# A change to a kernel

A Trainium2 kernel in raw Bass. Each change is traced through the code before it is run; then its result is given, and at the end why.

## The inputs

From the reference program:

~~~python
D_MODEL = 1024
BATCH = 1
SEQ = 512
DEPTH = 1
HEAD_DIM = 64
N_ATTN_HEADS = 8
N_HGRN_HEADS = 8
ATTN_WIDTH = N_ATTN_HEADS * HEAD_DIM
HGRN_WIDTH = N_HGRN_HEADS * HEAD_DIM
MIX_WIDTH = ATTN_WIDTH + HGRN_WIDTH
IN_PROJ_WIDTH = 3 * ATTN_WIDTH + 4 * HGRN_WIDTH
DILATED_CONFIGS = ((128, 1), (512, 4), (2048, 16))
ATTN_BLOCK = 128
HGRN_CHUNK = 32
N_GROUPS = 4
EXPERTS_PER_GROUP = 8
N_EXPERTS = N_GROUPS * EXPERTS_PER_GROUP
EXPERT_TOP_K = 2
D_EXPERT = 512
MOE_BLOCK = 128
EPS = 1e-6
DEPTH_2 = 2
GRID_W = 64
CTX_LEN = 256
N_EVEN = (DEPTH_2 + 1) // 2
N_ODD = DEPTH_2 // 2
D_FF = 4 * D_MODEL
N_MOD = 6
F32 = jnp.float32
MLA_HEADS = 8
MLA_NOPE = 64
MLA_ROPE = 32
MLA_V = 64
MLA_QK = MLA_NOPE + MLA_ROPE
MLA_Q_RANK = 3 * D_MODEL // 8
MLA_KV_RANK = D_MODEL // 4
ROPE_THETA = 10000.0
Q_BLOCK = 128
GLA_HEADS = 4
GLA_DK = 64
GLA_DV = 128
GLA_GATE_RANK = 16
GLA_GATE_NORM = 16.0
GLA_CHUNK = 64
GDN_HEADS = 8
GDN_DK = 64
GDN_DV = 128
GDN_CONV = 3
GDN_CHUNK = 64
def setup_inputs(seed=0):
    out = dict(first_inputs(seed))
    for name, value in second_inputs(seed + 1).items():
        if name != "x":
            out[name + "_2"] = value
    return out
def setup_inputs(seed=0):
    import zlib
    import numpy as np
    out = dict(_drawn_inputs(seed))
    spreads = {}
    factors = {'b_group': 4.838,
     'b_router': 4.939,
     'norm1_w_2': 2.678,
     'mla_q_norm_2': 8.0,
     'mla_w_uq_2': 3.189,
     'mla_kv_norm_2': 8.0,
     'gla_gate_bias_2': 8.0,
     'gla_o_norm_2': 7.632,
     'gdn_o_norm_2': 27.261,
     'norm2_w_2': 5.972}
    for name, (base, spread) in spreads.items():
        noise = np.random.default_rng([zlib.crc32(name.encode()), seed]).standard_normal(out[name].shape)
        drawn = base * np.exp(spread * noise) if base else spread * noise
        out[name] = jnp.asarray(drawn.astype(out[name].dtype))
    for name, factor in factors.items():
        out[name] = (out[name] * factor).astype(out[name].dtype)
    return out
~~~

## The kernel

This version passes the check below. Parts that the changes do not touch are left out, as marked.

~~~python
from contextlib import ExitStack
import numpy as np
import concourse.bass as bass
from concourse import mybir
class Parts:
    pass
P = 128
D = 1024
KT = D // P
S = 512
CTX = 256
TT = S + CTX
BANK = 512
EPS = 1e-6
HEADS = 8
# ... lines 16 to 50 left out
    mult = ((dist >= 0) & (dist <= 128)) * 1.0 + ((dist >= 0) & (dist % 4 == 0)) + ((dist >= 0) & (dist % 16 == 0))
# ... lines 52 to 84 left out
def setup(nc, ctx, d):
    E = Parts()
    E.nc, E.d = nc, d
    E.ps = ctx.enter_context(nc.psum_tensor("ps", [P, 8 * BANK], FP))
    E.bank = lambda b, w=BANK, p=P: E.ps[0:p, b * BANK:b * BANK + w]
    E.hT = ctx.enter_context(nc.sbuf_tensor("hT", [P, KT, TT], FP))
    E.aT = ctx.enter_context(nc.sbuf_tensor("aT", [P, KT, TT], FP))
    E.vcol = ctx.enter_context(nc.sbuf_tensor("vcol", [P, 256], FP))
    E.base = ctx.enter_context(nc.sbuf_tensor("base", [P, 3 * P + 32], FP))
    E.ident, E.ones, E.blk64 = (E.base[:, i * P:(i + 1) * P] for i in range(3))
    E.fold = E.base[:, 3 * P:3 * P + 32]
    E.mod = ctx.enter_context(nc.sbuf_tensor("mod", [P, 2, 6 * KT, 2], FP))
    E.nw = ctx.enter_context(nc.sbuf_tensor("norm_weights", [P, 2, 2, KT, 2], FP))
    E.v = lambda name, i: E.vcol[:, VEC_AT[name] + i:VEC_AT[name] + i + 1]
    def sem(name):
        return nc.alloc_semaphore(name=name)
# ... lines 101 to 106 stand in the diff
    base_in, vec_in, ctx_in, x_in = sem("base_loaded"), sem("vec_loaded"), sem("ctx_loaded"), [sem(f"x_loaded{t}") for t in range(4)]
    vec_turned, x_turned, x_act, x_dve, ctx_turned, squared, rooted, diagonal = (sem(f"open_{x}") for x in (
        "vec_turned", "x_turned", "x_act", "x_dve", "ctx_turned", "squared", "rooted", "diagonal"))
    with ExitStack() as c:
        sb = lambda n, s: c.enter_context(nc.sbuf_tensor(n, s, FP))
        vrow, xr, cr, sq = sb("vec_rows", [P, 2, P]), sb("x_rows", [P, 4, D]), sb("ctx_rows", [P, 2, D]), sb("x_squares", [P, 4, D])
        total, rstd, diag = sb("x_total", [P, 4]), sb("x_rstd", [P, 4]), sb("x_diag", [P, 4, P])
# ... lines 114 to 176 left out
def ring_of(E, c, name, ws, slots=2, at_once=True, room=None, early=0):
# ... lines 178 to 183 left out
    def fetch(sp):
        for j, w in enumerate(ws[0:slots]):
            at = early if j == 0 else 0
            if at:
                sp.dma_start(G.tile(j, w)[:, :, 0:at], w[:, :, 0:at]).then_inc(G.early, 16)
            sp.dma_start(G.tile(j, w)[:, :, at:], w[:, :, at:]).then_inc(G.loaded[j], 16)
# ... lines 190 to 196 left out
class Squares:
    def __init__(self, E, name, T):
        self.E, self.T = E, T
        self.squared, self.added = E.sem(f"{name}_squared"), E.sem(f"{name}_squares_added")
    @staticmethod
    def square_of(E, n, T):
        return E.aT[:, 5 + n % 2, 0:T]
    @staticmethod
    def sum_of(E, T):
        return E.aT[:, KT - 1, 0:T]
    def square(self, act, n):
        if n >= 2:
            act.wait_ge(self.added, max(1, n - 2))
# ... lines 210 to 222 stand in the diff
        self.segs = [(0, S)] + ([(S, T)] if T > S else [])
        self.high, self.low = sb("x_high"), sb("x_low")
# ... lines 225 to 240 stand in the diff
        for k in range(KT):
            act.wait_ge(self.scaled, len(self.segs) * (k + 1))
            for s, (a, b) in enumerate(self.segs):
                act.activation(self.high[:, k, a:b], self.E.aT[:, k, a:b], ACT.Identity, bias=self.shift(k, s)).then_inc(self.x_high, 1)
    def lows(self, dve):
        E, rstd, ns = self.E, Squares.sum_of(self.E, self.T), len(self.segs)
        def scale(k):
            for s, (a, b) in enumerate(self.segs):
# ... lines 249 to 252 left out
        for k in range(KT):
            if k + 1 < KT:
                scale(k + 1)
            for s, (a, b) in enumerate(self.segs):
                dve.wait_ge(self.x_high, ns * k + s + 1)
                last = dve.scalar_tensor_tensor(out=self.low[:, k, a:b], in0=E.aT[:, k, a:b], scalar=self.shift(k, s),
# ... lines 259 to 264 stand in the diff
        pass
    def highs(self, act):
# ... lines 267 to 269 left out
    def lows(self, dve):
        E = self.E
# ... lines 272 to 275 left out
        for k in range(KT):
            if k + 1 < KT:
                scale(k + 1)
# ... lines 279 to 284 stand in the diff
        (self.copied, self.ctx_rooted, self.ctx_scaled, self.ctx_high, self.logged, self.squared_root, self.first_root, self.ratio,
         self.second_log, self.second_root, self.joint, self.weighed, self.whole, self.latent_out) = (E.sem(f"{name}_{x}") for x in (
             "copied", "ctx_rooted", "ctx_scaled", "ctx_high", "logged", "squared_root", "first_root", "ratio", "second_log",
             "second_root", "joint", "weighed", "whole", "latent_out"))
        at = lambda k: E.aT[:, k, 0:S]
        self.sums_out, self.log, self.inverse, self.mean, self.root2 = at(5), at(6), at(4), at(3), at(2)
        self.both, self.ctx_root = at(7), E.aT[:, 7, S:TT]
    def sums(self, pe):
        E = self.E
        pe.wait_ge(self.copied, 1)
        for row, bank in ((0, 4), (64, 5)):
            last = pe.matmul(E.bank(bank), E.ones[row:row + 1, :], self.sums_out[row:row + 1, :], start=True, stop=True)
        last.then_inc(self.summed, 1)
    def root(self, act):
        E = self.E
        act.activation(self.sums_out, E.bank(6), ACT.Copy).then_inc(self.copied, 1)
        act.activation(self.ctx_root, E.bank(7, CTX), ACT.Ln, scale=1.0 / D, bias=EPS).then_inc(self.ctx_rooted, 1)
        act.wait_ge(self.ctx_rooted, 1)
        act.activation(self.ctx_root, self.ctx_root, ACT.Exp, scale=-0.5).then_inc(self.ctx_rooted, 1)
        act.wait_ge(self.summed, 1)
        act.activation(self.log, E.bank(4), ACT.Ln, scale=1.0 / D, bias=EPS).then_inc(self.logged, 1)
        act.wait_ge(self.logged, 1)
        act.activation(self.inverse, self.log, ACT.Exp, scale=-1.0).then_inc(self.squared_root, 1)
        act.activation(self.roots, self.log, ACT.Exp, scale=-0.5).then_inc(self.first_root, 1)
        act.wait_ge(self.ratio, 1)
        act.activation(self.root2, self.mean, ACT.Ln, scale=1.0 / D, bias=EPS).then_inc(self.second_log, 1)
        act.wait_ge(self.second_log, 1)
        act.activation(self.root2, self.root2, ACT.Exp, scale=-0.5).then_inc(self.second_root, 1)
# ... lines 313 to 317 left out
        E = self.E
# ... lines 319 to 321 left out
        E = self.E
# ... lines 323 to 337 left out
        E = self.E
# ... lines 339 to 356 left out
        E = self.E
# ... lines 358 to 366 left out
def gemm(E, name, jobs, banks=8, split=None, ahead=None, normed=None, squares=None, then_fetch=None, then=None, stream=None):
    nc, sem = E.nc, E.sem
    full = sem(f"{name}_bank_full")
    ends, at = [], 0
# ... lines 371 to 373 left out
    freed = {"act": sem(f"{name}_act_freed"), "dve": sem(f"{name}_dve_freed")}
    units = [(j, u) for j, job in enumerate(jobs) for u in job["units"]]
    count, freed_at = {"act": 0, "dve": 0}, []
    for _, (_, who, _, _) in units:
# ... lines 378 to 380 left out
    for u, (j, (_, _, _, part)) in enumerate(units):
# ... lines 382 to 388 left out
    with ExitStack() as c:
# ... lines 390 to 415 left out
        def _(sp):
# ... lines 417 to 421 left out
            for j, job in enumerate(jobs):
# ... lines 423 to 428 left out
                if "second" in job:
                    sp.dma_start(tile(j)[:, :, 0:job["w"].shape[2]], job["w"]).then_inc(loaded[j % slots], 16)
                    at, more = job["second"]
                    sp.dma_start(tile(j)[:, :, at:at + more.shape[2]], more).then_inc(loaded[j % slots], 16)
# ... lines 433 to 437 left out
        def _(pe):
# ... lines 439 to 444 stand in the diff
                    last = pe.matmul(E.bank(u % banks, t1 - t0, m), w[:, panel_of[u] % parts, k, 0:m], xp[:, k, t0:t1],
                                     start=(k == 0 and i == 0), stop=(k == kt - 1 and i == 2))
                return last
            if normed:
# ... lines 449 to 456 left out
            for u, (j, (mms, _, _, part)) in enumerate(units):
# ... lines 458 to 462 left out
                if u >= banks:
                    who, n = freed_at[u - banks]
                    pe.wait_ge(freed[who], n)
                if part and part[0] == TURNED:
                    for of in part[1]:
                        for who, n in taken(of):
                            pe.wait_ge(freed[who], n)
# ... lines 470 to 475 left out
                else:
                    first = panel < 0
# ... lines 478 to 480 left out
                    for k in range(kt):
                        if first:
                            pe.wait_ge(x_low, k + 1)
                        last = parts_of(u, k)
# ... lines 485 to 490 stand in the diff
                    eng.activation(xh[:, k, :], x[:, k, 0:T], ACT.Copy).then_inc(x_high, 1)
# ... lines 492 to 567 left out
def feature_unit(E, x, n0, m, t0, t1, who, ev, kt=KT):
# ... lines 569 to 571 left out
def token_unit(E, x, t0, n, who, ev, kt=KT, pick=None):
# ... lines 573 to 584 left out
def norm(E, name, src, dst, kt, width, T, scale, shift=None, segs=None):
    nc, sem = E.nc, E.sem
    segs = segs or [(0, T)]
    parts = [(0, min(T, BANK))] + ([(BANK, T)] if T > BANK else [])
    squared, summed, rooted, scaled = (sem(f"{name}_{x}") for x in ("squared", "summed", "rooted", "scaled"))
# ... lines 590 to 620 left out
def gated_norm(E, name, o, dst, tiles, T, width, summer, scale, gate, gate_T=None):
    nc, sem = E.nc, E.sem
    squared, summed, rooted, scaled = (sem(f"{name}_{x}") for x in ("squared", "summed", "rooted", "scaled"))
# ... lines 624 to 660 left out
    turned, act_out, dve_out = (E.sem(f"{name}_{x}") for x in ("turned", "act_out", "dve_out"))
# ... lines 662 to 682 left out
N_MOD, D_FF = 6, 4 * D
# ... lines 684 to 688 left out
        nc, sem = E.nc, E.sem
        self.E = E
# ... lines 691 to 734 left out
        E, b0 = self.E, VEC_AT["ada_b_2"] + 48 * layer
# ... lines 736 to 746 left out
    nc, d, sem = E.nc, E.d, E.sem
    hT, aT = E.hT, E.aT
# ... lines 749 to 754 left out
        H.f, H.i, H.gate, H.key = (later[:, i // 2, 4 * S * (i % 2):4 * S * (i % 2 + 1)].rearrange("p (n t) -> p n t", n=4) for i in range(4))
# ... lines 756 to 760 left out
        normed = NormedOpening(E, ahead, "n1", S, lambda k, s: E.v("norm1_g", k), None)
# ... lines 762 to 802 left out
def resid_gemm(E, name, w, x, T, gate, squares=None, then_fetch=None, then=None, ahead=None):
    segs = [(0, S)] + ([(S, T)] if T > S else [])
# ... lines 805 to 811 left out
    gemm(E, name, [dict(w=kn(w[:, g * 512:(g + 1) * 512]),
                        units=[feature_unit(E, x, n * P, P, a, b, "dve", ev(4 * g + n, s, a, b))
                               for n in range(4) for s, (a, b) in enumerate(segs)]) for g in range(2)],
         split=(x, KT, T), squares=squares, then_fetch=then_fetch, then=then, ahead=ahead)
def dilated(E, qT, kT, V, H, stream):
    nc, d, sem = E.nc, E.d, E.sem
    C, NC = 32, S // 32
    units = [(j, i) for j in range(4) for i in range(4)]
# ... lines 820 to 827 left out
        bias, reset = sb("dil_bias", [P, HEADS, 512]), sb("hg_reset", [P, S])
# ... lines 829 to 999 left out
def hgrn(E, qkv, H, stream, project):
    nc, d, sem = E.nc, E.d, E.sem
    C, NC = 32, S // 32
    aT = E.aT
# ... lines 1004 to 1007 left out
    with ExitStack() as c:
        sb = lambda nm, s: c.enter_context(nc.sbuf_tensor(nm, s, FP))
        mask, dS, decx, AT = sb("hg_mask", [P, P]), sb("hg_dS", [P, 64, NC]), sb("hg_decx", [P, 64, NC]), sb("hg_AT", [P, 2, 2, S])
        sq, rstd, asq, arstd = sb("hg_sq", [P, 2, S]), sb("hg_rstd", [P, 2, S]), sb("dil_sq", [P, 4, S]), sb("dil_rstd", [P, S])
# ... lines 1012 to 1017 left out
        with nc.Block() as block:
# ... lines 1019 to 1028 left out
            def _(pe):
# ... lines 1030 to 1044 left out
                def gain(j):
# ... lines 1046 to 1050 left out
                    for ch in range(NC):
                        t, r = ch // 4, ch % 4
                        for h2 in range(2):
                            col, at = (2 * j + h2) * 64, r * BANK + 64 * t
# ... lines 1055 to 1121 left out
                outputs(3)
                modulate()
# ... lines 1124 to 1129 stand in the diff
                def copy_keys(j):
                    act.wait_ge(turned, j + 1)
# ... lines 1132 to 1139 left out
                def take(j):
# ... lines 1141 to 1145 left out
                    act.activation(sq[:, j % 2, :], oT[:, j, :], ACT.Square).then_inc(squared, 1)
                def root(j):
# ... lines 1148 to 1150 left out
                    act.activation(rstd[:, j % 2, :], E.bank(j % 2), ACT.Ln, scale=1.0 / 64, bias=EPS).then_inc(rooted, 1)
# ... lines 1152 to 1221 left out
N_EXP, N_GRP, D_EXP = 32, 4, 512
# ... lines 1223 to 1235 left out
def route(E, R):
    nc, d, sem = E.nc, E.d, E.sem
    with ExitStack() as c:
# ... lines 1239 to 1247 left out
        summed, rooted, scaled, logits, biased, by_token, v, a, ranked, counted, turned, rest, high, low, eye_out = (
            sem(f"route_{x}") for x in ("summed", "rooted", "scaled", "logits", "biased", "by_token", "dve", "act", "ranked", "counted",
                                        "turned", "rest", "high", "low", "eye_out"))
        rstd = Squares.sum_of(E, S)
        units = [(t, half) for half in range(2) for t in range(4)]
        bank_of = lambda u: (2, 3, 4, 5, 7)[u % 5]
        piece = lambda half: slice(half * P // 2, (half + 1) * P // 2)
        with nc.Block() as block:
            @block.sync
            def _(sp):
# ... lines 1258 to 1265 stand in the diff
                    if u >= 5:
                        pe.wait_ge(low, u - 4)
                    for i in range(4):
                        last = pe.matmul(E.bank(bank_of(u))[:, i * P:(i + 1) * P], E.aT[:, 4 * half + i, t * P:(t + 1) * P], E.ident,
                                         start=(i == 0), stop=False, skip_group_check=True)
                    last.then_inc(turned, 1)
                def less_high(u):
                    t, half = units[u]
                    pe.wait_ge(high, u + 1)
                    pe.matmul(E.bank(bank_of(u)).rearrange("p (f k) -> p f k", k=KT), eye[:], by_pieces(R.xh[:, t, :], KT)[:, piece(half), :],
                              start=False, stop=True, skip_group_check=True).then_inc(rest, 1)
# ... lines 1277 to 1297 left out
                pe.matmul(E.bank(0, P), R.before[:], rows, start=True, stop=False, skip_group_check=True)
                for i in range(1, 4):
                    last = pe.matmul(E.bank(0, P)[:, 32 * i:], E.ones, rows[:, 0:32 * (4 - i)], start=False, stop=(i == 3), skip_group_check=True)
                last.then_inc(ranked, 1)
                pe.wait_ge(v, 61)
                pe.matmul(E.bank(1, 32), E.ones, of_all[:], start=True, stop=True).then_inc(counted, 1)
            @block.scalar
# ... lines 1305 to 1311 stand in the diff
                def negative_high(u):
                    t, half = units[u]
# ... lines 1314 to 1412 left out
def experts(E, R):
    nc, d, sem = E.nc, E.d, E.sem
    FT = D_EXP // P
    FR = mybir.dt.float32r
    with ExitStack() as c:
# ... lines 1418 to 1421 left out
        sg, hid, hidT = sb("e_silu", [P, D_EXP]), sb("e_hid", [P, D_EXP]), sb("e_hidT", [P, FT, P])
# ... lines 1423 to 1625 left out
        last_in, last_out, squared, square_in = (sem(f"exp_last_{n}") for n in ("scattered", "added", "squared", "square_in"))
# ... lines 1627 to 1659 left out
    nc, d, sem = E.nc, E.d, E.sem
# ... lines 1661 to 1663 left out
        R.wr, R.bias, R.iota, R.before, R.slot = sb("r_w", [P, KT, 36]), sb("r_bias", [36, 1]), sb("r_iota", [P, 8]), sb("r_before", [P, P]), \
# ... lines 1665 to 1667 left out
        R.in_g, R.in_u, R.in_d, R.route_in = (sem(f"exp_{n}_loaded") for n in ("gate", "up", "down", "route"))
# ... lines 1669 to 1673 left out
        R.gate, R.key = sb("r_gate", [P, 4, N_EXP]), sb("r_key", [P, 4, N_EXP])
# ... lines 1675 to 1678 left out
def first_block(E):
    with ExitStack() as c:
        room = c.enter_context(E.nc.sbuf_tensor("ring", [P, 2, KT * 512], FP))
# ... lines 1682 to 1685 left out
MW = 256
CHUNKS = 4
def mlp_weight(E, layer, g):
    CW, ST = D_FF // CHUNKS, D_FF // CHUNKS // MW
    w1, w2 = E.d["mlp_w1_2"][layer], E.d["mlp_w2_2"][layer]
    chunk, st = g // (2 * ST), g % (2 * ST)
# ... lines 1692 to 1729 left out
def output_and_mlp(E, c, layer, T, w, ring, ahead, fetch, follow=None):
    with ExitStack() as c1:
        W = WeightParts(E, c1, f"mlp{layer}", ring)
        with ExitStack() as c2:
            if len(ahead.places) < 2:
                ahead.places.append(c2.enter_context(E.nc.sbuf_tensor(f"wout{layer + 2}_room", [P, 2, KT * MW], FP)))
# ... lines 1736 to 1741 left out
def odd_layer(E, c, ring):
    w = E.d["gdn_w_out_2"][0]
    room = c.enter_context(E.nc.sbuf_tensor("odd_room", [P, 2, KT * 256], FP))
# ... lines 1745 to 1755 left out
def mlp(E, layer, T, W, end, ring, next_weights):
    nc, d, sem = E.nc, E.d, E.sem
    name = f"mlp{layer}"
    segs = [(0, S)] + ([(S, T)] if T > S else [])
    ns = len(segs)
    CW = D_FF // CHUNKS
    HT, ST, NT = CW // P, CW // MW, MW // P
    STEPS = 2 * ST * CHUNKS
    U = NT * ns
    unit = [(n, s, a, b) for n in range(NT) for s, (a, b) in enumerate(segs)]
    weight = lambda g: mlp_weight(E, layer, g)
    with ExitStack() as c:
        sb = lambda n, s, dt=FP: c.enter_context(nc.sbuf_tensor(f"{name}_{n}", s, dt))
        wh, wl, w_high, w_low = W.high, W.low, W.w_high, W.w_low
        normed = Normed(E, c, name, T, lambda k, s: E.nw[:, layer, 1, k, s:s + 1], lambda k, s: E.mod[:, layer, 24 + k, s:s + 1])
# ... lines 1771 to 1773 left out
        (full, relus, squares, h_high, h_low, added) = (sem(f"{name}_{x}") for x in (
            "full", "relu", "squared", "h_high", "h_low", "added"))
        bank = lambda st, n, s, w: E.bank(4 * (st % 2) + 2 * n + s, w)
        with nc.Block() as block:
            @block.gpsimd
            def _(pool):
                end.add(pool)
            @block.sync
            def _(sp):
# ... lines 1783 to 1785 left out
                for i, w in enumerate(next_weights):
                    sp.wait_ge(w_low, STEPS - 1 + i)
                    sp.dma_start(ring.tile(i, w), w).then_inc(ring.loaded[i], 16)
# ... lines 1789 to 1794 stand in the diff
                        high, low = (xh, xl) if up else (hh, hl)
                        pe.wait_ge(w_low, 2 * ST * chunk + st + 1)
                        if st == 0:
                            for u in range(U):
                                pe.wait_ge(added, U * (ST * chunk + 2) + u + 1)
                            for k in range(KT):
                                pe.wait_ge(x_low, k + 1)
                                for n, s, a, b in unit:
                                    for p, (w, x) in enumerate(((wh, high), (wh, low), (wl, high))):
                                        last = pe.matmul(bank(st, n, s, b - a), w[:, st % 2, k, n * P:(n + 1) * P], x[:, k, a:b],
# ... lines 1805 to 1808 left out
                        for u, (n, s, a, b) in enumerate(unit):
                            if up == (i >= 2):
                                pe.wait_ge(relus, U * (ST * chunk + (i - 2) % ST) + u + 1)
                            else:
                                pe.wait_ge(added, U * (ST * chunk + i + 2) + u + 1)
                            for k in range(KT):
                                if u == 0 and i == 0:
                                    pe.wait_ge(h_low, NT + HT * chunk + k + 1)
                                for p, (w, x) in enumerate(((wh, high), (wh, low), (wl, high))):
# ... lines 1818 to 1823 stand in the diff
                act.sem_inc(h_high, NT)
                normed.root(act)
                normed.highs(act)
                def steps(chunk, last_st):
                    for st in range(2 * ST):
                        done = U * (2 * ST * chunk + st)
                        if st < ST:
                            tiles = NT * (ST * chunk + st)
                            for u, (n, s, a, b) in enumerate(unit):
                                act.wait_ge(full, done + u + 1)
                                if s == 0:
                                    act.wait_ge(squares, tiles + n + 1)
                                    act.wait_ge(h_high, tiles + n + 1)
                                act.activation(r[:, n, a:b], bank(st, n, s, b - a), ACT.Relu).then_inc(relus, 1)
                            for n in range(NT):
                                act.wait_ge(relus, ns * (tiles + n + 1))
                                act.activation(hh[:, NT * st + n, :], r[:, n, :], ACT.Square).then_inc(h_high, 1)
                        else:
                            act.wait_ge(full, done + U)
# ... lines 1843 to 1883 left out
def even_mixer(E, ring, project):
    nc, d, sem = E.nc, E.d, E.sem
    w = d["even_w_in_2"][0]
    aT = E.aT
    segs = [(0, S), (S, TT)]
    with ExitStack() as c:
# ... lines 1890 to 1897 left out
        X.loaded, X.count = sem("even_loaded"), 80
# ... lines 1899 to 1906 left out
        ws = [kn(w[:, a:b]) for a, b in ((0, 384), (384, 640), (1184, 1440), (1440, 1696), (672, 928), (928, 1184), (1696, 1952), (1952, 2208), (2208, 2240))]
# ... lines 1908 to 1910 left out
        normed = NormedTwice(E, ahead, "even", lambda k, s: E.nw[:, 0, 0, k, s:s + 1], lambda k, s: E.mod[:, 0, k, s:s + 1], kpe[:, 0:S])
# ... lines 1912 to 1940 left out
def mla_units(E, qh, kh, V, project):
    nc, sem = E.nc, E.sem
    units = [(j, i, h2, 0 if i < 4 else S) for j in range(4) for i in range(6) for h2 in range(2)]
    n = len(units)
    scored, maxed, exped, inverted, divided, turned, evac_a, evac_v, summed, latent_out, ctx_out = (sem(f"mla_{x}") for x in (
        "scored", "maxed", "exped", "inverted", "divided", "turned", "evac_act", "evac_dve", "summed", "latent_out", "ctx_out"))
    with ExitStack() as c:
# ... lines 1948 to 1952 left out
        with nc.Block() as block:
# ... lines 1954 to 1957 left out
            def _(pe):
# ... lines 1959 to 1975 left out
                def outputs(w):
# ... lines 1977 to 1982 left out
                    for k in range(K):
                        for h2 in range(2):
                            h = 2 * j + h2
                            last = pe.matmul(E.ps[64 * h2:64 * h2 + 64, 6 * BANK + i * P:6 * BANK + (i + 1) * P],
                                             V[:, k0 // P + k, h * 64:(h + 1) * 64], pT[:, w % 2, h2, k * P:(k + 1) * P],
                                             start=(k == 0), stop=(k == K - 1), skip_group_check=True)
                    last.then_inc(summed, 1)
                for t in range(n + 5):
                    if t < n:
                        scores(t)
                    if 3 <= t <= n + 2:
# ... lines 1994 to 1999 stand in the diff
                    act.wait_ge(maxed, u + 1)
                    if u >= 3:
                        act.wait_ge(turned, u - 2)
                    act.activation(pr[:, u % 3, 0:length(u)], score(u, length(u)), ACT.Exp, bias=neg[:, u:u + 1],
# ... lines 2004 to 2010 left out
                def store(w):
# ... lines 2012 to 2015 left out
                    if i == 5:
                        act.wait_ge(summed, w + 1)
                        act.activation(E.aT[:, j, S:TT], E.bank(7, CTX), ACT.Copy).then_inc(ctx_out, 1)
# ... lines 2019 to 2056 left out
QK = 96
def step_of(z, ch):
    return (ch + 4 if ch < 8 else ch - 8) if z == 0 else 11 - ch
def gla_and_queries(E, X, cq, ckv, gq, gk, gv, gg, glow, qh, V, gate_dram):
    nc, d, sem = E.nc, E.d, E.sem
# ... lines 2062 to 2064 left out
    segs = [(0, S), (S, TT)]
    own = E.aT[:].rearrange("p k t -> p (k t)")
    St = own.rearrange("p (q s v) -> p q s v", q=4, v=P)
    sq, rstd = lambda n: E.aT[:, n, :], lambda n: E.aT[:, 5 + n, :]
# ... lines 2069 to 2382 left out
    nc, d, sem = E.nc, E.d, E.sem
    segs = [(0, S), (S, TT)]
    sq, rstd, dst = (lambda k: E.aT[:, 6 + k % 2, :]), (lambda k: E.aT[:, k, :]), (lambda k: E.aT[:, 4 + k, :])
    wide = lambda k: E.ps[:, 2 * (k % 2) * BANK:2 * (k % 2) * BANK + TT]
    units = [(h, a, b) for h in range(HEADS) for a, b in segs]
# ... lines 2388 to 2391 left out
        gated, gate_in, loaded, squared, summed, logged, rooted, scaled, unit, unit_out, swapped, partner, owned, done = (sem(f"kag_{n}") for n in (
            "gated", "gate_in", "loaded", "squared", "summed", "logged", "rooted", "scaled", "unit", "unit_out", "swapped", "partner", "own", "done"))
# ... lines 2394 to 2501 left out
def odd_mixer(E, ring, conv_room, project):
    nc, d, sem = E.nc, E.d, E.sem
    w = d["gdn_w_in_2"][0]
    gate_dram = nc.dram_tensor("gdn_gate", [P, KT, S], FP).ap()
    with ExitStack() as c:
# ... lines 2507 to 2514 left out
        gate, ab = room[:, 0:KT * S].rearrange("p (k t) -> p k t", k=KT), room[0:32, KT * S:KT * S + TT]
# ... lines 2516 to 2519 left out
        normed = Normed(E, c2, "odd", TT, lambda k, s: E.nw[:, 1, 0, k, s:s + 1], lambda k, s: E.mod[:, 1, k, s:s + 1])
        conv = ring_of(E, c2, "conv", [conv_weight(w, g) for g in range(2)], at_once=False, room=conv_room)
        silu = lambda dst: act_copy(dst, ACT.Silu)
        ws = odd_weights(E)
# ... lines 2524 to 2530 left out
        G.S = own[:, NCH * 256:NCH * 256 + 2048].rearrange("p (i n) -> p i n", i=2)
# ... lines 2532 to 2541 left out
        self.E, self.U, self.eye, self.loaded = E, U, eye, E.sem("delta_cst")
# ... lines 2543 to 2550 left out
class ChunkGates:
# ... lines 2552 to 2619 left out
    def inputs(self, dve):
# ... lines 2621 to 2623 left out
        for z in range(2):
            ins = dve.tensor_tensor(self.x.rearrange("p s (z n) -> p s z n", z=2)[:, :, z], self.raw[:, :, z, 0, :],
# ... lines 2626 to 2650 left out
def short_conv(E, w, q, k, vc, xh, xl, ring, own, gates, constants):
# ... lines 2652 to 2656 left out
    squared, summed, rooted, used, turned, keys_out = (sem(f"l2_{x}") for x in ("squared", "summed", "rooted", "used", "turned", "keys_out"))
    loaded, ring = ring.loaded, ring.ring[:].rearrange("p s (k n) -> p s k n", k=KT)
    with ExitStack() as c:
# ... lines 2660 to 2666 left out
        with nc.Block() as block:
# ... lines 2668 to 2675 left out
            def _(pe):
                def turn_keys(m, bank):
# ... lines 2678 to 2683 stand in the diff
                        pe.wait_ge(padded, n - 2)
                    for half, (a, b) in enumerate(((0, S), (S, TT)) if n >= 4 else ((0, S),)):
# ... lines 2686 to 2694 left out
                    if AHEAD <= n < AHEAD + 8:
                        e, T = n - AHEAD, items[n - AHEAD][1]
                        pe.wait_ge(squared, e + 1)
# ... lines 2698 to 2824 left out
def delta(E, G, O, room, more, gate_dram, project, constants):
    nc, d, sem = E.nc, E.d, E.sem
    with ExitStack() as c:
        sb = lambda n, s: c.enter_context(nc.sbuf_tensor(n, s, FP))
        U, eye, lev, cst_in = constants.U, constants.eye, constants.lev.rearrange("p l (z n) -> p l z n", z=2), constants.loaded
        squares = E.hT[:, :, S + P:TT]
        vn, ss = sb("gdn_vn", [P, 1024]), sb("gdn_squares", [P, 32])
        gate = G.vt[:].rearrange("p c h n -> p (c h n)")[:, 0:KT * S].rearrange("p (k t) -> p k t", t=S)
        names = ("E", "EB", "N", "N0", "N1", "N2", "Tt", "T", "M", "Tb", "LU", "EM", "eg", "qd", "qk", "KG", "ke", "Wt")
        B = []
        for p in range(2):
            b = {}
            for i, n in enumerate(names):
                at = 6 * p + i
                spare = 512 * (4 * p + i - 6)
# ... lines 2840 to 2851 left out
        piece = lambda u, r, b, at, half: E.ps[64 * half:64 * half + 64, (2 * (u % 2) + b) * BANK + 256 * r + 64 * at:
                                               (2 * (u % 2) + b) * BANK + 256 * r + 64 * at + 64]
        pieces = lambda u, r, b, at: E.ps[:, (2 * (u % 2) + b) * BANK + 256 * r + 64 * at:(2 * (u % 2) + b) * BANK + 256 * r + 64 * at + 64]
        state = lambda b, at, half, kind: E.ps[64 * half:64 * half + 64, (4 + 2 * kind + b) * BANK + P * at:(4 + 2 * kind + b) * BANK + P * at + P]
        rows = lambda t, half: t[64 * half:64 * half + 64]
        both = lambda t: t.rearrange("p (b n) -> p b n", b=2)
        lat = lambda u: u >= 4
        two = lambda n: [sem(f"delta_{n}{i}") for i in range(2)]
# ... lines 2860 to 2868 stand in the diff
        def after(eng, s_, u, i=1, per=1):
            if u >= 0:
# ... lines 2871 to 2875 left out
        def norm_by(eng, s, c_):
            at = 8 * (s - 8) + 4 * c_
            o = O[:, complete(s)[c_]].rearrange("p a n -> p (a n)").rearrange("p (i n) -> p i n", n=P)
            return eng.tensor_tensor(o, o, ss[:, at:at + 4].unsqueeze(2).to_broadcast([P, 4, P]), ALU.mult)
        with nc.Block() as block:
            @block.sync
            def _(sp):
                project.fetch(sp, 0)
                sp.wait_ge(uu, STEPS)
                sp.dma_start(G.vt[:].rearrange("p c h n -> p (c h n)")[:, 0:KT * S], gate_dram.rearrange("p k t -> p (k t)")).then_inc(gate_in, 16)
                project.fetch(sp, 1)
                sp.wait_ge(gate_in, 16)
            @block.tensor
            def _(pe):
# ... lines 2890 to 2924 left out
                def first(u):
# ... lines 2926 to 2932 left out
                def product(u, l):
                    b = B[u % 2]
                    after(pe, nl, u, l, LEVELS - 1)
                    after(pe, tt, u, l, 7)
                    n_, t_ = zaj(b[f"N{l % 3}"]), iz(b["Tt"])
                    for i in range(4):
                        for g in range(2):
                            for z in range(2):
                                last = mm(piece(u, 0, g, i, z), rows(n_, g)[:, z, i // 2, i % 2], rows(t_, g)[:, z, i])
                    last.then_inc(m[u % 2], 1)
                    for i in range(4):
                        for g in range(2):
                            last = pe.transpose(pieces(u, 1, g, i), rows(b["Tt"], g)[:, P * i:P * i + P], rows(eye, g))
                    last.then_inc(t[u % 2], 1)
# ... lines 2947 to 3070 left out
                for late in range(2):
                    for u, (i, h) in enumerate(out_units):
                        for ch in range(4 * h, 4 * h + 4):
                            if (ch in complete(LAST)) != bool(late):
                                continue
                            if late:
                                pe.wait_ge(normed_v, 1) if ch == LAST - 4 else pe.wait_ge(normed_p, 7)
                            elif u == 0:
                                pe.wait_ge(normed_p, 6)
                            elif u == 6:
                                pe.wait_ge(oadd, 2 * step_lat(LAST))
                            last = pe.transpose(E.bank(u).rearrange("p (g c t) -> p g c t", g=2, c=4)[:, :, ch % 4],
# ... lines 3083 to 3088 stand in the diff
                    b = B[u % 2]
                    after(act, m, u, l, 5)
# ... lines 3091 to 3105 left out
                def half(s):
                    act.wait_ge(ws, s + 1)
                    if lat(s - 1):
                        act.wait_ge(oo, step_lat(s - 1))
                    elif s:
                        act.wait_ge(ds, s)
# ... lines 3112 to 3122 left out
                def norm_of(s):
# ... lines 3124 to 3126 left out
                    for c_, ch in enumerate(complete(s)):
                        for i in range(4):
                            at = 8 * (s - 8) + 4 * c_ + i
# ... lines 3130 to 3162 left out
            def _(dve):
# ... lines 3164 to 3265 left out
                norm_by(dve, LAST, 0).then_inc(normed_v, 1)
# ... lines 3267 to 3275 stand in the diff
                mask = lambda m_: m_.unsqueeze(2).to_broadcast([P, 2, 4, 64])
                z4 = lambda t_: blocks(t_).rearrange("p (z i) n -> p z i n", z=2)
                cols = lambda q, u: q[:, u, :].rearrange("p (z i) -> p z i", z=2).unsqueeze(3).to_broadcast([P, 2, 4, 64])
                def logs(u):
                    after(pool, gj, u - 2)
                    after_lat(pool, gb, u - 2)
                    tt_(z4(B[u % 2]["LU"]), mask(U[:]), cols(G.LA, u)).then_inc(lu[u % 2], 1)
                def causal(u):
                    after(pool, e, u)
                    after_lat(pool, qk, u - 2)
                    tt_(z4(B[u % 2]["EM"]), z4(B[u % 2]["E"]), mask(U[:])).then_inc(em[u % 2], 1)
# ... lines 3287 to 3307 left out
                for n in range(STEPS + 2):
# ... lines 3309 to 3329 left out
                    if n - 3 >= 8:
                        pool.wait_ge(rooted, 2 * (n - 3 - 7))
                        for c_ in range(2):
                            norm_by(pool, n - 3, c_).then_inc(normed_p, 1)
                pool.wait_ge(rooted, 2 * (LAST - 7))
                norm_by(pool, LAST, 1).then_inc(normed_p, 1)
# ... lines 3336 to 3341 left out
def put_out(E, out):
    nc = E.nc
    with ExitStack() as c:
        sb = lambda n, s: c.enter_context(nc.sbuf_tensor(n, s, FP))
        rows, diag, rstd = sb("out_rows", [P, 4, D]), sb("out_diag", [P, KT, P]), sb("out_rstd", [P, 4])
        weighed, summed, rooted, turned, act_out, dve_out, stored = (E.sem(f"out_{n}") for n in (
            "weighed", "summed", "rooted", "turned", "act_out", "dve_out", "stored"))
        with nc.Block() as block:
            @block.tensor
            def _(pe):
# ... lines 3352 to 3357 stand in the diff
                    t, half = u // 2, u % 2
# ... lines 3359 to 3367 left out
            def _(act):
                act.preload_act_table_set("natural_log_exp_and_others")
                act.wait_ge(summed, 1)
                act.activation(rstd[:], E.bank(7, 4), ACT.Ln, scale=1.0 / D, bias=EPS).then_inc(rooted, 1)
# ... lines 3372 to 3412 left out
~~~

## The check

Each version is built for the chip and then run in the instruction-level simulator with its race detector on. The run must end, and the outputs must be finite and agree with the reference within bounds. A version can fail by a data race, a semaphore race, a deadlock, NaN or inf, wrong values, a read of memory that it has not written, or a refusal by the build. The simulator fills memory that was never written with NaN and refuses most reads of bytes that still belong to an earlier tile.

## Change 1, to the kernel above

~~~diff
--- before.py
+++ after.py
@@ -101,6 +101,9 @@
     E.sem = sem
     E.cst = lambda name: d["cst"][:, CST_AT[name][0]:CST_AT[name][0] + CST_AT[name][1]]
     return E
+def constant_products(E, pe, bank, count):
+    for _ in range(count):
+        pe.matmul(E.bank(bank, P), E.ones, E.ident, start=True, stop=True)
 def opening(E, ring):
     nc, d, sem = E.nc, E.d, E.sem
     rows = (P, N_VEC - P)
@@ -210,13 +213,28 @@
         act.activation(self.square_of(self.E, n, self.T), self.E.hT[:, n, 0:self.T], ACT.Square).then_inc(self.squared, 1)
     def add(self, pool):
         total = self.sum_of(self.E, self.T)
-        for n in range(1, KT - 1):
+        for n in range(1, KT - 2):
             pool.wait_ge(self.squared, n + 1)
             if n > 1:
                 pool.wait_ge(self.added, n - 1)
             pool.tensor_tensor(total, self.square_of(self.E, 0, self.T) if n == 1 else total, self.square_of(self.E, n, self.T), ALU.add)\
                 .then_inc(self.added, 1)
+    @staticmethod
+    def product(E, pe, tile, T, start, stop):
+        for a in range(0, T, S):
+            b = min(a + S, T)
+            last = pe.matmul(E.ps[:, a:b], E.ones, tile[:, a:b], start=start, stop=stop, skip_group_check=True)
+        return last
+    def begin_sums(self, pe):
+        pe.wait_ge(self.added, KT - 3)
+        self.product(self.E, pe, self.sum_of(self.E, self.T), self.T, True, False)
+        pe.wait_ge(self.squared, KT - 1)
+        self.product(self.E, pe, self.square_of(self.E, KT - 2, self.T), self.T, False, False)
+    @staticmethod
+    def end_sums(E, pe, T):
+        return Squares.product(E, pe, Squares.square_of(E, KT - 1, T), T, False, True)
 class Normed:
+    pause = 18
     def __init__(self, E, c, name, T, scale, shift):
         sb = lambda n: c.enter_context(E.nc.sbuf_tensor(f"{name}_{n}", [P, KT, T], mybir.dt.float32r))
         self.E, self.T, self.scale, self.shift = E, T, scale, shift
@@ -225,16 +243,12 @@
         self.summed, self.rooted, self.scaled, self.x_high, self.x_low = (E.sem(f"{name}_{x}") for x in (
             "summed", "rooted", "scaled", "x_high", "x_low"))
     def sums(self, pe):
-        E = self.E
-        for a, b in self.segs:
-            pe.matmul(E.ps[:, 6 * BANK + a:6 * BANK + b], E.ones, Squares.sum_of(E, self.T)[:, a:b], start=True, stop=False)
-            last = pe.matmul(E.ps[:, 6 * BANK + a:6 * BANK + b], E.ones, Squares.square_of(E, KT - 1, self.T)[:, a:b], start=False, stop=True)
-        last.then_inc(self.summed, 1)
+        Squares.end_sums(self.E, pe, self.T).then_inc(self.summed, 1)
     def root(self, act):
         E, rstd = self.E, Squares.sum_of(self.E, self.T)
         act.preload_act_table_set("natural_log_exp_and_others")
         act.wait_ge(self.summed, 1)
-        act.activation(rstd, E.ps[:, 6 * BANK:6 * BANK + self.T], ACT.Ln, scale=1.0 / D, bias=EPS).then_inc(self.rooted, 1)
+        act.activation(rstd, E.ps[:, 0:self.T], ACT.Ln, scale=1.0 / D, bias=EPS).then_inc(self.rooted, 1)
         act.wait_ge(self.rooted, 1)
         act.activation(rstd, rstd, ACT.Exp, scale=-0.5).then_inc(self.rooted, 1)
     def highs(self, act):
@@ -259,6 +273,7 @@
                                                 in1=self.high[:, k, a:b].bitcast(FP), op0=ALU.add, op1=ALU.subtract)
             last.then_inc(self.x_low, 1)
 class NormedOpening(Normed):
+    pause = 20
     def sums(self, pe):
         pass
     def root(self, act):
@@ -279,6 +294,7 @@
             dve.wait_ge(self.x_high, k + 1)
             dve.tensor_tensor(self.low[:, k, :], E.aT[:, k, 0:S], self.high[:, k, :].bitcast(FP), ALU.subtract).then_inc(self.x_low, 1)
 class NormedTwice(Normed):
+    pause = 32
     def __init__(self, E, c, name, scale, shift, roots):
         Normed.__init__(self, E, c, name, TT, scale, shift)
         self.roots, self.weights = roots, c.enter_context(E.nc.sbuf_tensor(f"{name}_weights", [P, KT], FP))
@@ -439,6 +455,9 @@
             before, panel = -1, -1
             if normed:
                 normed.sums(pe)
+                constant_products(E, pe, 0, normed.pause)
+            elif split:
+                constant_products(E, pe, 0, 11)
             def parts_of(u, k):
                 _, t0, t1, m = units[u][1][3]
                 for i, (w, xp) in enumerate(((wh, xh), (wh, xl), (wl, xh))):
@@ -485,6 +504,11 @@
                 last.then_inc(full, 1)
                 if stream:
                     stream.beside(pe, u)
+            if squares:
+                for first in range(squares.T // CTX // 2 + squares.T // CTX % 2):
+                    who, n = freed_at[len(units) - banks + first]
+                    pe.wait_ge(freed[who], n)
+                squares.begin_sums(pe)
         def part_of_x(eng, me):
             for k in range(kt):
                 if me == "act":
@@ -1124,6 +1148,7 @@
                 sums(2)
                 stream.fold(pe, 1)
                 sums(3)
+                constant_products(E, pe, 5, 14)
             @block.scalar
             def _(act):
                 act.preload_act_table_set("natural_log_exp_and_others")
@@ -1258,8 +1283,7 @@
                 sp.dma_start(pieces(R.wd), pair(d["w_down"], 0)).then_inc(R.in_d, 16)
             @block.tensor
             def _(pe):
-                pe.matmul(E.bank(6), E.ones, rstd, start=True, stop=False)
-                pe.matmul(E.bank(6), E.ones, Squares.square_of(E, KT - 1, S), start=False, stop=True).then_inc(summed, 1)
+                Squares.end_sums(E, pe, S).then_inc(summed, 1)
                 pe.wait_ge(R.route_in, 112)
                 def row(u):
                     t, half = units[u]
@@ -1305,7 +1329,7 @@
             def _(act):
                 act.preload_act_table_set("natural_log_exp_and_others")
                 act.wait_ge(summed, 1)
-                act.activation(rstd, E.bank(6), ACT.Ln, scale=1.0 / D, bias=EPS).then_inc(rooted, 1)
+                act.activation(rstd, E.bank(0), ACT.Ln, scale=1.0 / D, bias=EPS).then_inc(rooted, 1)
                 act.wait_ge(rooted, 1)
                 act.activation(rstd, rstd, ACT.Exp, scale=-0.5).then_inc(rooted, 1)
                 act.activation(eye[:], E.ident, ACT.Copy).then_inc(eye_out, 1)
@@ -1789,6 +1813,7 @@
             @block.tensor
             def _(pe):
                 normed.sums(pe)
+                constant_products(E, pe, 0, normed.pause)
                 with pe.Fori(0, CHUNKS) as chunk:
                     for st in range(2 * ST):
                         up, i = st < ST, st % ST
@@ -1818,6 +1843,11 @@
                                     last = pe.matmul(bank(st, n, s, b - a), w[:, st % 2, k, n * P:(n + 1) * P], x[:, k, a:b],
                                                      start=(k == 0 and p == 0), stop=(k == KT - 1 and p == 2))
                             last.then_inc(full, 1)
+                pe.wait_ge(added, U * (ST * CHUNKS + ST - 1))
+                if next_weights:
+                    end.begin_sums(pe)
+                else:
+                    constant_products(E, pe, 0, 11)
             @block.scalar
             def _(act):
                 act.sem_inc(squares, NT)
@@ -1994,6 +2024,7 @@
                         turns(t - 3)
                     if t >= 5 and t % 2:
                         outputs((t - 5) // 2)
+                constant_products(E, pe, 0, 6)
             @block.scalar
             def _(act):
                 def exps(u):
@@ -2678,6 +2709,7 @@
                     for i, (ch, j) in enumerate((ch, j) for ch in (m, m + 1) for j in range(2)):
                         last = pe.transpose(E.bank(bank)[:, i * P:(i + 1) * P], k[:, ch, j].rearrange("a g t -> a (g t)"), E.ident)
                     last.then_inc(turned, 1)
+                constant_products(E, pe, 0, 12)
                 for n in range(tiles):
                     pe.wait_ge(w_low, n + 1)
                     if n >= 3:
@@ -2860,9 +2892,9 @@
         (lu, gj, gb, t1, ab_, eg, e, eb, em, kk, kq, nn, qk, nl, x, tt, m, t, mc, tc, w, wt, kg, ke, qd, n0) = (two(n) for n in (
             "LU", "Gj", "gb", "t1", "abs", "eg", "E", "EB", "EM", "KK", "KQ", "N", "qk", "Nl", "X", "Tt", "M", "T", "M_out", "T_out",
             "W", "W_out", "KG", "ke", "qd", "N0"))
-        uu, ws, vna, vnv, ds, st, sg, oo, oadd, gate_in, os_, squared, rooted, normed_p, normed_v, turned = (sem(f"delta_{n}") for n in (
+        uu, ws, vna, vnv, ds, st, sg, oo, oadd, gate_in, os_, squared, rooted, normed_p, normed_v, turned, first_out = (sem(f"delta_{n}") for n in (
             "U", "WS", "vn_act", "vn_dve", "DS", "S", "SG", "O", "O_add", "gate_in", "OS", "squared", "rooted", "normed_pool",
-            "normed_dve", "turned"))
+            "normed_dve", "turned", "first_out"))
         complete = lambda s: (s - 4, 11 - s)
         LAST = STEPS - 1
         out_units = [(i, h) for i in range(4) for h in range(2)]
@@ -3083,6 +3115,8 @@
                                                 O[:, ch, i % 2, P * (i // 2):P * (i // 2) + P], E.ident)
                         if late:
                             last.then_inc(turned, 1)
+                pe.wait_ge(first_out, 1)
+                constant_products(E, pe, 0, 22)
             @block.scalar
             def _(act):
                 def take(u, l):
@@ -3267,9 +3301,11 @@
                 dve.wait_ge(gate_in, 16)
                 for u, (i, h) in enumerate(out_units):
                     dve.wait_ge(turned, u + 1)
-                    dve.scalar_tensor_tensor(out=E.aT[:, i:i + 5:4, 256 * h:256 * h + 256], in0=E.bank(u).rearrange("p (g n) -> p g n", g=2),
-                                             scalar=E.v("gdn_o_norm_2", 0), in1=gate[:, i:i + 5:4, 256 * h:256 * h + 256],
-                                             op0=ALU.mult, op1=ALU.mult)
+                    ins = dve.scalar_tensor_tensor(out=E.aT[:, i:i + 5:4, 256 * h:256 * h + 256], in0=E.bank(u).rearrange("p (g n) -> p g n", g=2),
+                                                   scalar=E.v("gdn_o_norm_2", 0), in1=gate[:, i:i + 5:4, 256 * h:256 * h + 256],
+                                                   op0=ALU.mult, op1=ALU.mult)
+                    if u == 0:
+                        ins.then_inc(first_out, 1)
             @block.gpsimd
             def _(pool):
                 tt_ = lambda out, a_, b_: pool.tensor_tensor(out, a_, b_, ALU.mult)
@@ -3352,6 +3388,7 @@
                 for t in range(4):
                     at = slice(t * P, (t + 1) * P)
                     pe.matmul(E.bank(7, 4)[:, t:t + 1], Squares.sum_of(E, S)[:, at], E.ones[:, 0:1], start=(t == 0), stop=False)
+                    pe.matmul(E.bank(7, 4)[:, t:t + 1], Squares.square_of(E, KT - 2, S)[:, at], E.ones[:, 0:1], start=False, stop=False)
                     last = pe.matmul(E.bank(7, 4)[:, t:t + 1], Squares.square_of(E, KT - 1, S)[:, at], E.ones[:, 0:1], start=False, stop=(t == 3))
                 last.then_inc(summed, 1)
                 for u in range(8):
~~~

### Trace

1. Hunks, in order.
- `constant_products(E, pe, bank, count)`: new helper. It issues `count` matmuls of `E.ones` and `E.ident` into `E.bank(bank, P)`, with no wait and no increment.
- `Squares.add`: the loop ends at KT-2. New `product`, `begin_sums` and `end_sums` use `E.ps[:, a:b]`, that is bank 0 and, for T=768, half of bank 1.
- `Normed`: `pause = 18`; `sums` becomes `end_sums(...).then_inc(self.summed, 1)`; `root` reads `E.ps[:, 0:self.T]` in place of bank 6 onward.
- `NormedOpening` gets `pause = 20` and `NormedTwice` gets `pause = 32`.
- `gemm`, PE start: `constant_products(E, pe, 0, normed.pause)` after `normed.sums(pe)`, or 11 products under `elif split`.
- `gemm`, PE end: waits on `freed`, then `squares.begin_sums(pe)`.
- `hgrn`: 14 products into bank 5.
- `route`: `end_sums`; the Ln reads `E.bank(0)`.
- `mlp`: `normed.pause` products into bank 0 after `normed.sums`; at the end a wait on `added`, then `begin_sums` or 11 products.
- `mla_units`: 6 products into bank 0. `short_conv`: 12 into bank 0.
- `delta`: new semaphore `first_out`, a wait on it, then 22 products into bank 0.
- `put_out`: one more matmul per t, reading `square_of(KT - 2)`.

2. Helper operands. `E.ones` and `E.ident` are [128,128] fp32 slices of `E.base` in SBUF. The output is `ps[0:128, bank*512 : bank*512+128]`, which is 512 bytes inside one 2 KiB bank. This is legal for TensorE.

3. `Squares.add` counts. With KT=8, n runs over 1..5, giving five increments of `added`. `square` waits `max(1, n - 2)`: n=2 needs 1, n=3 needs 1, n=6 needs 4, n=7 needs 5. Square 6 overwrites `aT[:, 5]`, last holding square 4, which the fourth addition reads. Square 7 overwrites `aT[:, 6]`, last holding square 5, which the fifth reads. The maximum wait of 5 equals the total, so nothing hangs. The sum in `aT[:, 7]` holds squares 0 to 5.

4. `begin_sums` and `end_sums`. `begin_sums` waits `added` ≥ KT-3 = 5 and multiplies the sum with start=True, then waits `squared` ≥ 7 and accumulates square 6 from `aT[:, 5]`. `end_sums` accumulates square 7 from `aT[:, 6]` in the next block. All eight squares are counted once. For T=768 the pieces are [0,512) and [512,768), one bank each.

5. Are the banks free when `begin_sums` starts in `gemm`? `resid_gemm` at T=512 has 2×4 = 8 units. T//256 = 2, so the loop runs once and takes `freed_at[0]`, the unit in bank 0. At T=768 there are 16 units; 3//2 + 1 = 2 trips take `freed_at[8]` and `freed_at[9]`, the last users of banks 0 and 1. `pe.wait_ge(freed[who], n)` closes it.

6. Are they free at the end of `mlp`? ST=4 and CHUNKS=4. The wait is U*(16+3) = 19U. The in-loop waits such as `added, U * (ST * chunk + 2) + u + 1` only make sense with an initial offset of 4U: up step 0 of chunk 1 waits 6U+u+1, while down step 2 of chunk 0 finishes its unit u at real count 2U+u+1. So 19U means 15U real, down steps 0 to 14. Step 14 is st=6, even, and used banks 0 to 3; step 15 uses banks 4 to 7. Banks 0 and 1 are free, subject to that offset, whose line is left out.

7. Does the pause in `mlp` touch what ACT is reading? The PE program now begins with these lines:
`normed.sums(pe)`, which is `Squares.end_sums(self.E, pe, self.T).then_inc(self.summed, 1)`, then `constant_products(E, pe, 0, normed.pause)`.
The object is built by `normed = Normed(E, c, name, T, ...)`, so `sums` is the base method and `pause` is 18.
ACT runs `act.wait_ge(self.summed, 1)` and then `act.activation(rstd, E.ps[:, 0:self.T], ACT.Ln, ...)`.
The sums lie in `ps[:, 0:T]`. `E.bank(0, P)` is `ps[0:128, 0:128]`. The same bytes are written by 18 matmuls with start=True.

8. Does any line hold PE until the Ln has read? After `summed` reaches 1, PE's next instruction is the first constant matmul. `constant_products` has no wait. `rooted`, which the Ln increments, is awaited by ACT for the Exp, but no printed line makes PE wait on it before the products. The first later PE waits, on `w_low`, `added` and `x_low`, come inside the Fori, after all 18. So the ACT read of bank 0 and the PE write of bank 0 are unordered.

9. Could queue order help? PE and ACT are separate instruction streams. The Trainium skill's PSUM page says two engines on one bank and quadrant at once raise an error and that colliding reads return wrong data; it asks for a semaphore guard by bank. There is none here. If a product lands first, columns 0 to 127 hold the column sums of the identity, 1.0 each, and rstd for the first 128 tokens is wrong. Both accesses become possible at the same moment, when the `end_sums` matmul completes.

10. The same pair in `gemm` for the odd mixer: `Normed(E, c2, "odd", TT, ...)` again takes base `sums` and `root`, so `normed.sums(pe)` followed by `constant_products(E, pe, 0, normed.pause)` repeats the conflict. `NormedTwice` differs: its `sums` writes banks 4 and 5, and its `root` reads banks 4 to 7 in the printed lines, so its 32 products miss them. `NormedOpening.sums` is `pass`; its root is left out.

11. `delta`: `pe.wait_ge(first_out, 1)` precedes the 22 products. `first_out` is incremented by the DVE instruction that reads `E.bank(0)` at u=0. This one is ordered.

12. `route`: `end_sums` fills bank 0 and ACT reads it. PE's turned units use banks 2, 3, 4, 5 and 7, and the next printed write of bank 0 is the ranking matmul, followed by a wait on `v` ≥ 61. The waits just ahead of it are left out.

13. `put_out`: it adds sum (0 to 5), square 6 and square 7. The last `mlp` has no `next_weights`, so nothing is summed twice. Inputs come from an earlier block.

14. `hgrn` bank 5 and `mla_units` bank 0: the lines that would settle the last readers of those banks are left out; undecided. `short_conv` writes bank 0 at block start and the printed lines show no rival reader.

15. Weighing. The accounting of squares and the hand-over of bank 0 between blocks close. The fault of steps 7 to 9 does not: moving the sums from bank 6 to bank 0 puts them under the unguarded products, in layer 0's `mlp` first and again in the odd mixer. Wrong values could follow, but the unordered access exists on every schedule and is met first. Forecast: the race detector reports a PSUM data race between the PE constant products and the ACT Ln read of bank 0.

Verdict before the run: it fails with a data race (chance of passing: 4 in 100).

### Result

The version failed with a data race.

~~~text
PsumBankConflict: PSUM bank conflict (core 0): Activation READ(ps) and the earlier PE WRITE(ps) both use PSUM bank 0, partitions 0-31, and nothing orders them: the earlier instruction is PE instruction #5898 and engine Activation is only synchronized with PE instructions through #5888.
Prior Instruction I-10137 :  PE Matmult out=[dt.float32@ps_set:[[4096, 128], [1, 128]]] in=[dt.float32@base_set:[[416, 128], [1, 128]], dt.float32@base_set+128:[[416, 128], [1, 128]]] start_tensor_calc=True stop_tensor_calc=True tile_size=(128, 128) tile_position=(0, 0) 
Current Instruction I-11084 : ACT Activation wait:S[mlp0_summed]>=1 out=[dt.float32@aT_set+5376:[[6144, 128], [1, 768]]] in=[dt.float32@ps_set:[[4096, 128], [1, 768]], 0.000001, 0.0009765625, 0] func=ActivationFunctionType.Ln  update:S[mlp0_rooted]++1
~~~

## Why change 1 failed

Another version passed the same check. Against the failing version:

~~~diff
--- before.py
+++ after.py
@@ -234,7 +234,7 @@
     def end_sums(E, pe, T):
         return Squares.product(E, pe, Squares.square_of(E, KT - 1, T), T, False, True)
 class Normed:
-    pause = 18
+    pause, spare = 18, 7
     def __init__(self, E, c, name, T, scale, shift):
         sb = lambda n: c.enter_context(E.nc.sbuf_tensor(f"{name}_{n}", [P, KT, T], mybir.dt.float32r))
         self.E, self.T, self.scale, self.shift = E, T, scale, shift
@@ -294,7 +294,7 @@
             dve.wait_ge(self.x_high, k + 1)
             dve.tensor_tensor(self.low[:, k, :], E.aT[:, k, 0:S], self.high[:, k, :].bitcast(FP), ALU.subtract).then_inc(self.x_low, 1)
 class NormedTwice(Normed):
-    pause = 32
+    pause, spare = 32, 0
     def __init__(self, E, c, name, scale, shift, roots):
         Normed.__init__(self, E, c, name, TT, scale, shift)
         self.roots, self.weights = roots, c.enter_context(E.nc.sbuf_tensor(f"{name}_weights", [P, KT], FP))
@@ -455,7 +455,7 @@
             before, panel = -1, -1
             if normed:
                 normed.sums(pe)
-                constant_products(E, pe, 0, normed.pause)
+                constant_products(E, pe, normed.spare, normed.pause)
             elif split:
                 constant_products(E, pe, 0, 11)
             def parts_of(u, k):
@@ -1813,7 +1813,7 @@
             @block.tensor
             def _(pe):
                 normed.sums(pe)
-                constant_products(E, pe, 0, normed.pause)
+                constant_products(E, pe, normed.spare, normed.pause)
                 with pe.Fori(0, CHUNKS) as chunk:
                     for st in range(2 * ST):
                         up, i = st < ST, st % ST
~~~

`Squares.product` puts the sum of squares in `E.ps[:, a:b]`: banks 0 and 1 for the 768 columns in the message. In `mlp`, PE runs `normed.sums(pe)`, which is `end_sums(...).then_inc(self.summed, 1)`, and at once `constant_products(E, pe, 0, normed.pause)`: 18 matmuls into `ps[:, 0:128]` with no wait. ACT waits `mlp0_summed` and reads `E.ps[:, 0:self.T]` for the Ln. The message fits: ACT is synchronized through #5888, and the conflicting `Matmult` of ones and identity is #5898. Nothing makes PE wait on `mlp0_rooted` first.

The passing kernel summed from bank 6 on (banks 6 and 7 for 768 columns) and issued no products; PE's next matmuls waited on `w_low` and `x_low`.

The repair gives `Normed` `spare = 7` and uses it in both calls, so products and Ln touch different banks: a cure for this pair. `NormedTwice` keeps 0, because its own sums and reads use high banks such as 4, 6 and 7. The odd mixer's like pair, named in the trace, is moved by the `gemm` call (that failure: not run).

The deciding rule stands in the message and the skill's PSUM page: two engines on one bank and quadrant need ordering. A chip could be harmed too: that page gives `PSUM_COLLISION` and wrong reads when the two accesses meet, and a product that lands before the Ln has read overwrites sums.

The trace in hindsight. The forecast was right. Steps 7 and 8 decided it: the products follow the sums into bank 0 with no wait before ACT's Ln. The message confirms the engines, bank 0 and `mlp0` as the first place, as step 15 said.

Step 10 is false in "its `root` reads banks 4 to 7 in the printed lines": the printed reads are `E.bank(4)`, `E.bank(6)` and `E.bank(7, CTX)`; no read of bank 5 is printed. Its conclusion about bank 0 stands for the printed lines. Step 10 is also false in "its root is left out": `def root(self, act):` of `NormedOpening` is the last line of its hunk's old text, and the kernel prints the body right after it, `pass`, so that class has no Ln to collide with its products.

Step 6's offset of 4U, the waits in step 12 and the last readers in step 14 rested on left-out lines. The near version's pass raises no objection in the simulator to the `hgrn`, `mla_units` and `route` accesses, which it keeps.

To carry over. When filler matmuls are put after a matmul whose result another engine reads, and the result is moved to a new PSUM bank in the same change, compare the filler's bank with that result's bank, and look for a PE wait on the reader's increment before the first filler.
